# A change to a kernel

A Trainium2 kernel in raw Bass. Each change is traced through the code before it is run; then its result is given, and at the end why.

## The inputs

From the reference program:

~~~python
D_MODEL = 1024
BATCH = 1
SEQ = 2048
DEPTH = 1
DEC_BATCH = 8
DEC_SEQ = 16
PAST_LEN = 1024
CHUNK = 64
Q_BLOCK = 128
HD = 64
FOX_HEADS = 8
FOX_WIDTH = FOX_HEADS * HD
DIFF_HEADS = 4
DIFF_WIDTH = DIFF_HEADS * 2 * HD
N_BUCKETS = 32
MAX_DISTANCE = 128
NORM_EPS = 1e-6
SCALE = HD ** -0.5
NEG_INF = -1e30
_SIZES = (FOX_WIDTH, FOX_WIDTH, FOX_WIDTH, FOX_WIDTH, FOX_HEADS,
          DIFF_WIDTH, DIFF_WIDTH, DIFF_WIDTH, DIFF_WIDTH, D_MODEL, D_MODEL)
IN_WIDTH = sum(_SIZES)
SPLIT_POINTS = tuple(sum(_SIZES[:i + 1]) for i in range(len(_SIZES) - 1))
kernel_name = "fox_diffattn_gated_hybrid_stream_step"
_drawn_inputs = setup_inputs
def setup_inputs(seed: int = 0) -> dict:
    key = jax.random.key(seed)
    ks = jax.random.split(key, 24)
    nrm = lambda k, shape, s=1.0: jax.random.normal(k, shape, jnp.float32) * s
    return {
        "x_prompt": nrm(ks[0], (BATCH, SEQ, D_MODEL)),
        "x_sample": nrm(ks[1], (DEC_BATCH, DEC_SEQ, D_MODEL)),
        "cache_fox_k": nrm(ks[2], (DEPTH, DEC_BATCH, PAST_LEN, FOX_HEADS, HD)),
        "cache_fox_v": nrm(ks[3], (DEPTH, DEC_BATCH, PAST_LEN, FOX_HEADS, HD)),
        "cache_fox_logf": jax.nn.log_sigmoid(3.0 + nrm(ks[4], (DEPTH, DEC_BATCH, PAST_LEN, FOX_HEADS))),
        "cache_diff_k": nrm(ks[5], (DEPTH, DEC_BATCH, PAST_LEN, DIFF_HEADS, 2, HD)),
        "cache_diff_v": nrm(ks[6], (DEPTH, DEC_BATCH, PAST_LEN, DIFF_HEADS, 2 * HD)),
        "norm_in_g": 1.0 + nrm(ks[7], (DEPTH, D_MODEL), 0.05),
        "w_in": nrm(ks[8], (DEPTH, D_MODEL, IN_WIDTH), D_MODEL ** -0.5),
        "b_forget": 3.0 + nrm(ks[9], (DEPTH, FOX_HEADS), 0.5),
        "lambda_q1": nrm(ks[10], (DEPTH, HD), 0.1),
        "lambda_k1": nrm(ks[11], (DEPTH, HD), 0.1),
        "lambda_q2": nrm(ks[12], (DEPTH, HD), 0.1),
        "lambda_k2": nrm(ks[13], (DEPTH, HD), 0.1),
        "subln_g": 1.0 + nrm(ks[14], (DEPTH, 2 * HD), 0.05),
        "w_up_fox": nrm(ks[15], (DEPTH, FOX_WIDTH, D_MODEL), FOX_WIDTH ** -0.5),
        "w_up_diff": nrm(ks[16], (DEPTH, DIFF_WIDTH, D_MODEL), DIFF_WIDTH ** -0.5),
        "w_o": nrm(ks[17], (DEPTH, D_MODEL, D_MODEL), D_MODEL ** -0.5),
        "rel_bias": nrm(ks[18], (N_BUCKETS, DIFF_HEADS), 0.5),
        "final_norm_g": 1.0 + nrm(ks[19], (D_MODEL,), 0.05),
    }
def setup_inputs(seed=0):
    import zlib
    import numpy as np
    out = dict(_drawn_inputs(seed))
    spreads = {}
    factors = {'cache_fox_logf': 4.818, 'lambda_q1': 8.0, 'lambda_q2': 3.144, 'subln_g': 4.587}
    for name, (base, spread) in spreads.items():
        noise = np.random.default_rng([zlib.crc32(name.encode()), seed]).standard_normal(out[name].shape)
        drawn = base * np.exp(spread * noise) if base else spread * noise
        out[name] = __import__('jax').numpy.asarray(drawn.astype(out[name].dtype))
    for name, factor in factors.items():
        out[name] = (out[name] * factor).astype(out[name].dtype)
    return out
~~~

## The kernel

This version passes the check below. Parts that the changes do not touch are left out, as marked.

~~~python
import collections
import itertools
import math
from contextlib import ExitStack
import numpy as np
import concourse.bass as bass
from concourse import mybir
F32 = mybir.dt.float32
F32R = mybir.dt.float32r
BF16 = mybir.dt.bfloat16
ALU = mybir.AluOpType
ACT = mybir.ActivationFunctionType
AX = mybir.AxisListType
D_MODEL, SEQ, DEC_BATCH, DEC_SEQ, PAST = 1024, 2048, 8, 16, 1024
HD, FOX_HEADS, DIFF_HEADS = 64, 8, 4
WIDTH = 512
N_BUCKETS, MAX_DISTANCE = 32, 128
EPS = 1e-6
NEG = -1e30
LAMBDA_INIT = 0.8 - 0.6 * math.exp(-0.3 * 0)
P = 128
TOKENS = SEQ + DEC_BATCH * DEC_SEQ
TILES = TOKENS // P
PROMPT_TILES = SEQ // P
DK = D_MODEL // P
COL = dict(fq=0, fk=512, fv=1024, fz=1536, fl=2048, dq=2056, dk=2568, dv=3080, dz=3592, ga=4104, gb=5128)
def wait(eng, sem, value, passed):
    eng.wait_ge(sem, value)
    if not isinstance(value, int):
        eng.sem_inc(passed, 1)
class Scope:
    def __init__(self, nc, ctx, prefix, keep):
        self.nc, self.ctx, self.prefix, self.keep = nc, ctx, prefix, keep
    def sb(self, name, shape, dt=F32):
        return self.ctx.enter_context(self.nc.sbuf_tensor(self.prefix + name, shape, dt))
    def ps(self, name, shape, dt=F32):
        return self.ctx.enter_context(self.nc.psum_tensor(self.prefix + name, shape, dt))
    def sem(self, name):
        sem = self.nc.alloc_semaphore(name=self.prefix + name)
        self.keep.append(sem)
        return sem
PASSES = [[(0, 512), (512, 512)], [(0, 384), (384, 384), (768, 384)]]
PASS_COLS = [1024, 1152]
PASS_PROMPT = [7, 9]
PAIRS = [(0, 4), (1, 5, 2, 6, 3, 7)]
def qkv(kinds, fts):
    return [(kind, COL[("d" if ft >= 4 else "f") + kind] + ft % 4 * P, ft) for ft in fts for kind in kinds]
COLUMNS = [("f", COL["fl"], 0)] + qkv("qkv", PAIRS[0])
# ... lines 49 to 51 left out
NT = len(COLUMNS)
NG = 2 * NT
def project(nc, d, keep, link):
    s = Scope(nc, None, "p_", keep)
    KT, KEYS, SEQS = KEY_TILES_S, PAST + DEC_SEQ, 4
# ... lines 57 to 69 left out
    fl, ax, ex, u, dd, lf = ([None, None] for _ in range(6))
    with ExitStack() as late:
        late_s = Scope(nc, late, "s_", keep)
        sel = late_s.sb("sel", [P, 3 * HD + 1 + DEC_SEQ])
        o_rows, o_s = late_s.sb("o_rows", [P, P]), late_s.sb("o", [P, HD])
        q_bd, kT_new = late_s.sb("q_bd", [P, SEQS, 2, 2, DEC_SEQ]), late_s.sb("kT_new", [HD, 2, SEQS * DEC_SEQ])
        s_stat, coef = late_s.sb("stat", [P, 4]), late_s.sb("coef", [P, 8])
        lam_in, lam_prod = late_s.sb("lam_in", [P, 4, HD]), late_s.sb("lam_prod", [P, 2, HD])
        causal = sel[:, 3 * HD + 1:]
        with ExitStack() as later:
            t_ = Scope(nc, later, "t_", keep)
            for n, tensor in (("fl", fl), ("ax", ax), ("ex", ex), ("dd", dd)):
                tensor[1] = t_.sb(n + "1", [FOX_HEADS, PASS_COLS[1]])
            u[1], lf[1] = ax[1], ex[1]
        with ExitStack() as later:
            t_ = Scope(nc, later, "t_", keep)
            lfT, cum_hi = t_.sb("lfT", [FOX_HEADS, SEQ]), t_.sb("cum_hi", [FOX_HEADS, SEQ], F32R)
            cum = lfT
            cum_lo = lfT[:].bitcast(F32R)
    with ExitStack() as space:
        s.ctx = space
        x = s.sb("x", [P, 3, D_MODEL])
        xn = s.sb("xn", [P, 2, D_MODEL])
        gain = s.sb("gain", [P, D_MODEL])
        ident = s.sb("ident", [P, P])
        raw = s.sb("raw", [P, 2, DK, P])
        w_hi = [s.sb(f"w_hi{i}", [P, DK, P], F32R) for i in range(2)]
        w_lo = [s.sb(f"w_lo{i}", [P, DK, P], F32R) for i in range(2)]
        ev = s.sb("ev", [P, 2, PASS_COLS[1]])
        ev_hi, ev_lo = s.sb("ev_hi", [P, PASS_COLS[1]], F32R), s.sb("ev_lo", [P, PASS_COLS[1]], F32R)
        rows = s.sb("rows", [P, PASS_COLS[1]])
        stat = s.sb("stat", [P, 4, TILES])
        ms, root, rstd = stat[:, 0], stat[:, 1], stat[:, 2]
        eps, bias, one = stat[:, 3, 0:1], stat[0:FOX_HEADS, 3, 1:2], stat[0:P, 3, 2:3]
        lf_rows = s.sb("lf_rows", [P, PASS_PROMPT[1], FOX_HEADS])
        with ExitStack() as first:
            t_ = Scope(nc, first, "t_", keep)
            BH = DEC_BATCH * FOX_HEADS
            for n, tensor in (("fl", fl), ("ax", ax), ("ex", ex), ("u", u), ("dd", dd), ("lf", lf)):
                tensor[0] = t_.sb(n, [FOX_HEADS, PASS_COLS[0]])
            past = t_.sb("past", [P, KEY_TILES_S, DEC_BATCH, FOX_HEADS])
            line = t_.sb("line", [BH, PAST + DEC_SEQ])
            cumS = t_.sb("cumS", [BH, PAST + DEC_SEQ])
            rb = t_.sb("rb", [N_BUCKETS, DIFF_HEADS])
            rbw = t_.sb("rbw", [N_BUCKETS, DIFF_HEADS, P])
            hot = t_.sb("hot", [N_BUCKETS, 2, REL])
            wide = t_.sb("wide", [P, 2, DIFF_HEADS, REL])
            band = t_.sb("band", [P, 2, DIFF_HEADS, BAND])
        h_hi.append(s.sb("h_hi1", [P, DK, PASS_COLS[1]], F32R))
        h_lo.append(s.sb("h_lo1", [P, DK, PASS_COLS[1]], F32R))
        tab = s.ps("tab", [P, 3 * 512])
        turn = [s.ps(f"turn{i}", [P, 512]) for i in range(3)]
        acc = [s.ps(f"acc{i}", [P, 512]) for i in range(2)]
    yield
    const_in, eps_set = s.sem("const_in"), s.sem("eps_set")
    x_in = [s.sem(f"x_in{i}") for i in range(3)]
    squared, rooted, inverted, scaled = (s.sem(n) for n in ("squared", "rooted", "inverted", "scaled"))
    h_hi_out, h_lo_out = s.sem("h_hi_out"), s.sem("h_lo_out")
    turned, turn_taken = s.sem("turned"), s.sem("turn_taken")
    w_in_ = [s.sem(f"w_in{i}") for i in range(2)]
    hi_made, lo_made, summed = s.sem("hi_made"), s.sem("lo_made"), s.sem("summed")
    taken = {"act": s.sem("taken_act"), "dve": s.sem("taken_dve")}
    split_hi_made, split_lo_made, split_stored = s.sem("split_hi_made"), s.sem("split_lo_made"), s.sem("split_stored")
    stored = [s.sem(f"stored{i}") for i in range(2)]
    rows_made, rows_stored, f_summed = s.sem("rows_made"), s.sem("rows_stored"), s.sem("f_summed")
    F_LO = 32
    f_act, f_dve, lf_out, lf_stored = s.sem("f_act"), s.sem("f_dve"), s.sem("lf_out"), s.sem("lf_stored")
    past_turned, line_made, lf_in, nckS_stored = (s.sem(n) for n in (
        "past_turned", "line_made", "lf_in", "nckS_stored"))
    tables_in, rbw_made, wide_ready, wide_taken, scratch_out, band_in, band_masked, band_stored = (s.sem(n) for n in (
        "tables_in", "rbw_made", "wide_ready", "wide_taken", "scratch_out", "band_in", "band_masked", "band_stored"))
    cum_step, nck_stored = s.sem("cum_step"), s.sem("nck_stored")
    k_staged, k_in, k_turned = s.sem("k_staged"), [s.sem(f"k_in{i}") for i in range(2)], s.sem("k_turned")
    small_in, v_in, sel_in, set_made = s.sem("small_in"), s.sem("v_in"), s.sem("sel_in"), s.sem("set_made")
    scored, added, maxed, weighed = (s.sem(n) for n in ("scored", "added", "maxed", "weighed"))
    v_inverted, v_summed, o_rows_made, merged, o_made, o_stored = (s.sem(n) for n in (
        "v_inverted", "v_summed", "o_rows_made", "merged", "o_made", "o_stored"))
    finished = s.sem("finished")
    kind_of = lambda g: COLUMNS[g % NT][0]
    pass_of = lambda g: g // NT
    chunks = lambda g: PASSES[pass_of(g)]
    tiles_of = lambda p: PASS_COLS[p] // P
    evictor = lambda g: "act" if kind_of(g) in "qzg" else "dve"
    def events():
        out = [("X", 0), ("X", 1), ("LW", 0), ("X", 2), ("N", 0), ("N", 1), ("W", 0)]
        def head(t):
            return [("H", t, 0), ("H", t, 1)]
        for t in range(4):
            out.append(("X", t + 3))
            out += head(t)
            if t == 0:
                out.append(("LW", 1))
            if t < 3:
                out.append(("N", t + 2))
            if t == 2:
                out.append(("W", 1))
        out += head(4) + [("N", 5), ("M", 0, 0), ("X", 7), ("LW", 2), ("LW", 3), ("N", 6)] + head(5)
        out += [("V", 0, 0), ("N", 7), ("M", 1, 0)] + head(6) + [("V", 1, 0)] + head(7)
        out += [("M", 0, 1), ("V", 0, 1), ("W", 2), ("M", 1, 1), ("V", 1, 1), ("R", 1), ("S", 1)]
        side = collections.defaultdict(list)
        def at(g, c, *items):
            side[g, c].extend(items)
        at(2, 0, ("F", 0, 0), ("B0",))
        for i in range(8):
            at(2 + i // 2, i % 2, ("B1", i))
        at(2, 1, ("F", 0, 1))
        at(3, 0, ("F", 0, 2))
        at(4, 0, ("F", 0, 3))
        at(4, 1, ("F", 0, 4))
        at(6, 0, ("B2",))
        at(7, 0, ("C0", 0))
        at(7, 1, ("C0", 1))
        at(9, 0, ("C1",))
        at(10, 0, ("B3",))
        for i in range(4 * UNITS):
            at(8 + i // 2, i % 2, ("KS", i))
        for i in range(9):
            at(14 + 3 * i, 0, ("X", 8 + i))
            at(16 + 3 * i, 0, ("N", 8 + i))
            at(17 + 3 * i, 0, ("H", 8 + i, 0))
            at(17 + 3 * i, 1, ("H", 8 + i, 1))
        for i in range(5):
            at(NT + 1 + i, 0, ("F", 1, i))
        at(NT + 8, 0, ("C2",))
        at(NT + 10, 0, ("C3",))
        slot = lambda n: (NT + n // 3, n % 3)
        for n in range(UNITS):
            s0 = FIRST_SLOT + STRIDE * n
            at(*slot(max(s0 - 5, 0)), ("UK", n))
            at(*slot(max(s0 - 2, 0)), ("U", n))
            at(*slot(s0 + 1), ("UV", n))
            if n == 0:
                at(*slot(s0 + 2), ("UL",))
            for b in range(SEQS):
                at(*slot(s0 + b // 2), ("K", n, b))
            at(*slot(s0 + 4), ("Q", n))
            at(*slot(s0 + 6), ("E", n, 0))
            at(*slot(s0 + 7), ("E", n, 1), ("E", n, 2))
            at(*slot(s0 + 8), ("PV", n))
            at(*slot(s0 + 9), ("G", n))
        s0 = FIRST_SLOT + STRIDE * UNITS + 4
        for n, slot_events in enumerate(link["attention"]["head"]):
            at(*slot(s0 + n), *(("ATT", ev_) for ev_ in slot_events))
        for g in range(2, NG):
            for c in range(len(chunks(g))):
                out.append(("M", g, c))
                if c == 0:
                    if g + 1 < NG:
                        out.append(("W", g + 1))
                    if g + 2 < NG:
                        out.append(("LW", g + 2))
                out.append(("V", g, c))
                out += side[g, c]
            if kind_of(g) in "qk":
                out.append(("R", g))
            if kind_of(g) == "k":
                out.append(("SR", g))
            if kind_of(g) != "f":
                out.append(("S", g))
        return out
    UNITS, FIRST_SLOT, STRIDE = 16, 4, 7
    EVENTS = events()
    acc_at, taken_at, turn_at = {}, {}, {}
    n_taken = {"act": 0, "dve": 0}
    split_at, rows_at, rows_in = {}, {}, {}
    n_stored = [0, 0]
    stored_at = {}
    for ev_ in EVENTS:
        if ev_[0] == "M":
            acc_at[ev_[1:]] = len(acc_at)
        elif ev_[0] == "V":
            n_taken[evictor(ev_[1])] += 1
            taken_at[ev_[1:]] = n_taken[evictor(ev_[1])]
            if kind_of(ev_[1]) == "k":
                rows_in[ev_[1:]] = len(rows_in) + 1
        elif ev_[0] in ("H", "E") or ev_[:1] + ev_[2:] == ("F", 4):
            turn_at[ev_] = len(turn_at)
        elif ev_[0] == "R":
            split_at[ev_[1]] = len(split_at) + 1
        elif ev_[0] == "S":
            g = ev_[1]
            n = 0
            if kind_of(g) in "zg":
                n = 2 - pass_of(g)
            elif kind_of(g) == "q":
                n = 4 * (1 - pass_of(g))
            elif kind_of(g) == "k":
                n = 1 - pass_of(g)
            elif kind_of(g) == "v":
                n = 4 * (2 - pass_of(g))
            n_stored[g % 2] += 16 * n
            stored_at[g] = n_stored[g % 2]
        elif ev_[0] == "SR":
            rows_at[ev_[1]] = 64 * (sum(2 - pass_of(g) for g in rows_at) + 2 - pass_of(ev_[1]))
    acc_user = {n: g for g, n in acc_at.items()}
    rows_before = {}
    for g in rows_at:
        rows_before[g] = max([rows_at[o] for o in rows_at if o < g] + [0])
    last_chunk = lambda g: (g, len(chunks(g)) - 1)
    OP = 1152
    PASS0 = max(acc_at[a] for a in acc_at if a[0] < NT) + 1
    S_SMALL, S_V, S_K = 16 * 12, 16 * 2, 16 * 2
    def unit(n):
        return n // 2, n % 2, n // 2 >= 4
    def cache(name, n):
        ft, g, diff = unit(n)
        src = d[("cache_diff_" if diff else "cache_fox_") + name][0]
        src = src.rearrange("b n h m e -> b n (h m e)" if diff and name == "k" else "b n h e -> b n (h e)")
        return src[g * SEQS:(g + 1) * SEQS].rearrange("b n c -> (b n) c")[:, ft % 4 * P:ft % 4 * P + P]
    def n_added(n):
        return sum(2 if unit(i)[2] else 3 for i in range(n))
    by_half = lambda keys: keys.rearrange("p (k h r) -> p h k r", h=2, r=32)
    by_bank = lambda keys: keys.rearrange("p (h k r) -> p h k r", h=2, r=32)
    def x_rows(t):
        if t == 7:
            return d["x_sample"].rearrange("b t m -> (b t) m")
        tile = t if t < 7 else t - 1
        return d["x_prompt"][0, tile * P:(tile + 1) * P, :]
    def h_cols(t):
        p = t // 8 if t < 8 else 1
        at = t if p == 0 else t - 8
        return p, slice(at * P, (at + 1) * P)
    def prompt_cols(p):
        return slice(0, 7 * P) if p == 0 else slice(7 * P, SEQ)
    def store_rows(sp, g, made, done):
        kind, p, ft = kind_of(g), pass_of(g), COLUMNS[g % NT][2]
        name, n_p = ("diff_" if ft >= 4 else "fox_") + kind, PASS_PROMPT[p] * P
        for i in range(4):
            part, col = slice(32 * i, 32 * i + 32), ft % 4 * P + 32 * i
            sp.dma_start(d[name + "_p"][prompt_cols(p), col:col + 32].rearrange("(t r) c -> r t c", r=32),
                         made[part, 0:n_p].rearrange("r (t c) -> r t c", c=32)).then_inc(done, 16)
            if p == 0:
                sp.dma_start(d[name + "_s"][:, col:col + 32].rearrange("(t r) c -> r t c", r=32),
                             made[part, n_p:n_p + P].rearrange("r (t c) -> r t c", c=32)).then_inc(done, 16)
    def sync(sp):
        for ev_ in EVENTS:
# ... lines 306 to 413 left out
            elif what == "UK":
                n = ev_[1]
                if n == 0:
# ... lines 417 to 421 left out
                    sp.wait_ge(summed, PASS0)
                    sp.wait_ge(k_staged, 16 * 4 * UNITS)
                for b in range(SEQS):
                    if n:
                        sp.wait_ge(k_turned, 2 * (SEQS * (n - 1) + b + 1))
                    sp.dma_start(k_raw[:, b].rearrange("p t j c -> p (t j c)"), d["kS"][n, :, b * PAST:(b + 1) * PAST]).then_inc(k_in[b // 2], 16)
            elif what == "KS":
                n, part = ev_[1] // 4, ev_[1] % 4
                h, m = part // 2, part % 2
# ... lines 431 to 471 left out
            elif what == "G":
# ... lines 473 to 476 left out
                sp.dma_start(d["oT"][ft, :, at:at + SEQS * DEC_SEQ], o_s[:]).then_inc(o_stored, 16)
        sp.wait_ge(o_stored, 16 * UNITS)
        for n in range(2):
            sp.wait_ge(stored[n], n_stored[n])
# ... lines 481 to 491 left out
    def quiet(eng):
        eng.wait_ge(o_stored, 16 * UNITS)
        eng.wait_ge(nck_stored, 32)
    def evict(eng, g, c):
# ... lines 496 to 503 left out
        at, n = chunks(g)[c]
# ... lines 505 to 609 left out
    def vector(dve):
# ... lines 611 to 614 left out
        for ev_ in EVENTS:
# ... lines 616 to 718 left out
            elif what == "Q":
                n = ev_[1]
                diff = unit(n)[2]
                dve.wait_ge(small_in, S_SMALL * (n + 1))
                if not diff:
                    tail = add[:, PAST:KEYS]
                    nc.vector.tensor_tensor(tail, tail, causal, ALU.add).then_inc(added, 1)
# ... lines 726 to 773 left out
    def tensor(pe):
        pe.wait_ge(const_in, 48)
        def turn_slot(ev_):
            n = turn_at[ev_]
            if n >= 3:
                pe.wait_ge(turn_taken, n - 2)
            return turn[n % 3]
        for ev_ in EVENTS:
# ... lines 782 to 818 left out
            elif what == "ATT":
                if ev_[1] == ("I", 3):
                    pe.wait_ge(o_made, UNITS)
                    pe.wait_ge(turn_taken, len(turn_at))
                link["attention"]["tensor"](pe, [ev_[1]])
# ... lines 824 to 896 left out
MERGE_N = 384
MERGE_EVEN = 5
MERGE_LAST = TOKENS - MERGE_EVEN * MERGE_N
N_DIFF = 4
STAGED = 8
def merge(nc, d, keep, link):
    s = Scope(nc, None, "e_", keep)
    N = MERGE_N
    HALF = D_MODEL // 2
# ... lines 906 to 913 left out
    with ExitStack() as space:
# ... lines 915 to 932 left out
        U = [[s.ps(f"U{i}{j}", [P, 512]) for j in range(2)] for i in range(2)]
# ... lines 934 to 950 left out
    CH = MERGE_EVEN + 1
# ... lines 952 to 954 left out
    ROWS = [(c, tt) for c in range(CH) for tt in range(rows_of(c))]
    row_at = {r: n for n, r in enumerate(ROWS)}
    WEIGHTS = [(h, k) for h in range(2) for k in range(DK)]
    NW = len(WEIGHTS)
    NH = NW // 2
    def y_step(c, j):
        out = [("Y", c, j), ("LY", c, j + 2) if j < 6 else ("LG", c, j - 6)]
        if j in (0, 1):
            out.append(("SQ", c, 2 + j))
        if j:
            out.append(("YL", c, j - 1))
        if j == 7:
            out.append(("YL", c, 7))
        return out
# ... lines 969 to 986 left out
    def events():
        out = []
        split = [[("W", n) for n in range(NH, NH + 4)], [("W", n) for n in range(NH + 4, NW)] + [("WO", 0), ("WO", 1)]]
        split += [[("WO", n) for n in range(a, b)] for a, b in ((2, 5), (5, 7), (7, 10), (10, 12), (12, 14), (14, 16))]
        closing = []
        def close():
            if closing:
                out.append(closing.pop(0))
        for c in range(CH):
            for dt in range(DK):
                out.append(("U", c, dt))
                if c == 0:
                    for kind, n in split[dt]:
                        out.append((kind, n))
                        if kind == "W" and n < NH + 4:
                            out.append(("LO", n - NH))
                        elif kind == "WO" and n + 4 < 2 * DK:
                            out.append(("LO", n + 4))
                    if dt == 7:
                        out += [("LX", 0, 0), ("LX", 0, 1)]
                if c + 1 < CH and dt < N_DIFF:
                    out.append(("LD", c + 1, dt))
                if c + 1 < CH and dt in (2, 4):
                    out.append(("SQ", c + 1, dt // 2 - 1))
                if c + 1 < CH and dt in (4, 6):
                    out.append(("MN", c + 1, dt // 2 - 2))
                out.append(("M", c, dt))
                if dt:
                    out.append(("ML", c, dt - 1))
                if dt == 7:
                    out.append(("ML", c, 7))
                close()
                if dt + 2 < DK:
                    out.append(("LG", c, dt + 2))
                elif c + 1 < CH:
                    out.append(("LY", c + 1, dt + 2 - DK))
            slots = [(tt, h) for tt in range(rows_of(c)) for h in range(2)]
            j = 0
            for n, (tt, h) in enumerate(slots):
                out.append(("O", c, tt, h))
                close()
                if c + 1 < CH:
                    if n in (2, 3):
                        out.append(("MN", c + 1, n))
                    while j < min(8, [2, 4, 5, 6, 7, 8][n]):
                        out += y_step(c + 1, j)
                        j += 1
                out.append(("RA", c, tt, h))
                if h == 1:
                    closing += [("RB", c, tt), ("RC", c, tt)]
        while closing:
            close()
        return out
    EARLY = early()
    EVENTS = events()
    Y_KIND = [("d", 0), ("d", 1), ("f", 0), ("f", 1), ("d", 2), ("f", 2), ("d", 3), ("f", 3)]
# ... lines 1043 to 1050 left out
    def up_part(parts, n):
        h, k = WEIGHTS[n]
        return parts[h][:, k, :]
    def staged(n):
        if n % STAGED < 4:
            return wo_slot(n)
        return link["v0"][:, n % 4 * 4:n % 4 * 4 + 4, :].rearrange("p a n -> p (a n)")
    def wo_slot(n):
        return x[:, n % 4 // 2, n % 2 * 512:n % 2 * 512 + 512]
    def x_rows(c, tt):
        if c == MERGE_EVEN and tt == 1:
            return d["x_sample"].rearrange("b t m -> (b t) m"), d["y_sample"]
        cut = slice(c * N + tt * P, c * N + tt * P + P)
        return d["x_prompt"][0, cut, :], d["y_prompt"][cut, :]
# ... lines 1065 to 1140 left out
    def finish(pool):
        for n in range(2):
            pool.wait_ge(x_out[n], 16 * len(ROWS[n::2]))
# ... lines 1144 to 1339 left out
KEY_TILES_S = PAST // P
BAND = 2 * P
REL = 3 * P
def relative_buckets():
    rel = np.arange(REL) - (BAND - 1)
    nb = N_BUCKETS // 2
    exact = nb // 2
    n = np.abs(rel)
    ratio = np.log(np.maximum(n, 1).astype(np.float32) / np.float32(exact))
    large = exact + (ratio / np.float32(math.log(MAX_DISTANCE / exact)) * np.float32(nb - exact)).astype(np.int32)
    bucket = np.where(rel > 0, nb, 0) + np.where(n < exact, n, np.minimum(large, nb - 1))
    table = np.zeros((N_BUCKETS, REL), np.float32)
    table[bucket, np.arange(REL)] += 1
    table[nb - 1] -= 1
    return np.stack([table, table[:, ::-1]], axis=1).copy()
QUERIES = 4 * P
BLOCKS = SEQ // QUERIES
CHUNK_KEYS = 1024
def prompt_attention(nc, d, keep, link):
    s = Scope(nc, None, "a_", keep)
    MAPS = 2
    FT = 8
    pair_of = lambda f: f // 2 + 4 * (f % 2)
    ROW_C = HD + 2
    E_SLOTS, W_SLOTS = 6, 3
# ... lines 1365 to 1396 left out
        sa = [s.ps(f"sa{i}", [P, CHUNK_KEYS]) for i in range(2)]
        cT = s.ps("cT", [P, 512])
        op = s.ps("op", [P, QUERIES])
        sb_ = [s.ps(f"sb{m}", [P, QUERIES]) for m in range(MAPS)]
    yield
    maps_in = [[s.sem(f"maps_in{f}{m}") for m in range(MAPS)] for f in range(2)]
    side_in, v_in = ([s.sem(f"{n}{f}") for f in range(2)] for n in ("side_in", "v_in"))
    const_in, const_set = s.sem("const_in"), s.sem("const_set")
    ones_set, causal_set = [s.sem(f"ones_set{f}") for f in range(2)], s.sem("causal_set")
    a_scored, a_maxed, a_summed = s.sem("a_scored"), s.sem("a_maxed"), s.sem("a_summed")
    f_dve, f_act, c_turned = s.sem("f_dve"), s.sem("f_act"), s.sem("c_turned")
    c_in = [s.sem(f"c_in{i}") for i in range(2)]
    b_scored, e_made, w_made, multiplied = (s.sem(n) for n in ("b_scored", "e_made", "w_made", "multiplied"))
    a_biased, b_biased = s.sem("a_biased"), s.sem("b_biased")
    e_masked, e_added, ones_made = s.sem("e_masked"), s.sem("e_added"), s.sem("ones_made")
    totalled, total_out, total_logged, o_guessed, o_step, o_divided, op_taken = (s.sem(n) for n in (
        "totalled", "total_out", "total_logged", "o_guessed", "o_step", "o_divided", "op_taken"))
    o_made = s.sem("o_made")
    stored = [s.sem(f"stored{i}") for i in range(2)]
    NB = FT * BLOCKS
    A_UNITS = []
    B_UNITS = []
    for b in range(NB):
        Q = b % BLOCKS
        for t in range(4):
            for m in range(MAPS):
                for c in range(1 + Q // 2):
                    A_UNITS.append((b, m, t, c))
        B_UNITS += [(b, kt) for kt in range(4 * Q + 4)]
    NA, NU = len(A_UNITS), len(B_UNITS)
    NUF = NU // FT
    is_diff = lambda b: b // BLOCKS % 2 == 1
    n_sums = list(itertools.accumulate([0] + [is_diff(a[0]) for a in A_UNITS]))
    n_added = list(itertools.accumulate([0] + [not is_diff(b) and kt > 0 for b, kt in B_UNITS]))
    n_total = list(itertools.accumulate([0] + [not is_diff(b) for b in range(NB)]))
    on_edge = lambda b, kt: not is_diff(b) and kt >= 4 * (b % BLOCKS)
    n_edge = list(itertools.accumulate([0] + [on_edge(b, kt) for b, kt in B_UNITS]))
    n_diff = list(itertools.accumulate([0] + [is_diff(b) for b, kt in B_UNITS]))
    a_width = lambda a: min(CHUNK_KEYS, (4 * (a[0] % BLOCKS) + a[2] + 1) * P - CHUNK_KEYS * a[3])
    a_first = {b: min(i for i, a in enumerate(A_UNITS) if a[0] == b) for b in range(NB)}
    a_last = {b: max(i for i, a in enumerate(A_UNITS) if a[0] == b) for b in range(NB)}
    b_first = {b: min(i for i, u in enumerate(B_UNITS) if u[0] == b) for b in range(NB)}
    b_last = {b: max(i for i, u in enumerate(B_UNITS) if u[0] == b) for b in range(NB)}
    two = lambda b: b % BLOCKS >= 2
    def banded(a):
        b, m, t, c = a
        tile = 4 * (b % BLOCKS) + t
        first = max((tile - 1) * P, c * CHUNK_KEYS)
        end = c * CHUNK_KEYS + a_width(a)
        return (end - first, first - (tile - 1) * P) if is_diff(b) and first < end else None
    n_biased = list(itertools.accumulate([0] + [banded(a) is not None for a in A_UNITS]))
    in_band = lambda b, kt: is_diff(b) and kt >= 4 * (b % BLOCKS) - 1
    n_band = list(itertools.accumulate([0] + [in_band(b, kt) for b, kt in B_UNITS]))
    dve_at, act_at = {}, {}
    for b in range(NB):
        for step in ((["min", "gap", "scale", "add"] if is_diff(b) else ["min"]) if two(b) else []) + ["const", "hi", "lo"]:
            dve_at[b, step] = len(dve_at) + 1
        for step in ((["exp"] if two(b) else []) + ["ln"] if is_diff(b) else []):
            act_at[b, step] = len(act_at) + 1
    def side_total(f):
        return 96 * (f // 2 + 1)
    LEAD = 9
    ONES_AT = 12
    STEP = 300
    a_work = list(itertools.accumulate([0] + [a_width(unit) + STEP for unit in A_UNITS]))
    RATE = 1.04 * a_work[NA] / NU
    FINISH = ["X", 0, 1, 2, None, None, 3]
    def events():
        head = [[] for _ in range(HEAD_FIRST + HEAD_SLOTS)]
        head[0] += [("I", 0)]
        for n, (m, part) in enumerate(HIGH):
            head[1 + n] += [("LM", 0, m, part)]
        head[4] += [("LS", 0)]
        for n, (m, part) in enumerate(CROSS):
            head[6 + 2 * n] += [("LM", 0, m, part)]
        head[HEAD_FIRST - 2] += [("I", 2)]
        head[22] += [("LV", 0)]
        head[HEAD_FIRST] += [("I", 3)]
        out, finish = [], []
        summed = set()
        def close(to, step):
            to.append(step)
            if step[0] == "F" and step[2] == 3:
                to.append(("F", step[1], 4))
        for n in range(HEAD_SLOTS):
            two_ = [2 * n, 2 * n + 1]
            head[HEAD_FIRST + n] += [("A", a) for a in two_]
            head[HEAD_FIRST + n] += [("X", a) for a in two_ if a + 1 < 2 * HEAD_SLOTS]
            if finish:
                close(head[HEAD_FIRST + n], finish.pop(0))
            b = A_UNITS[two_[1]][0]
            if two_[1] == a_last[b]:
                finish += [("F", b, step) for step in (2, 3)]
        done = 2 * HEAD_SLOTS
        def pass_a(until):
            nonlocal done
            while done < until:
                b = A_UNITS[done][0]
                if done == a_first[b]:
                    while any(step[0] == "F" and step[1] <= b - 2 for step in finish):
                        stages(1)
                out.append(("A", done))
                if done > a_first[b] and done - 1 not in summed:
                    out.append(("X", done - 1))
                if done == a_last[b]:
                    finish.extend(("X", done) if n == "X" else ("F", b, n) for n in FINISH)
                done += 1
                yield
        def stages(n):
            for _ in range(n):
                if finish:
                    step = finish.pop(0)
                    if step[-1] is not None:
                        close(out, step)
        def target(u):
            need = max([a_work[a_last[x] + 1] - RATE * max(0, b_first[x] - LEAD - u) for x in range(2, NB)
                        if b_first[x] - LEAD >= u] + [0])
            return next(n for n in range(NA + 1) if a_work[n] >= need)
        def multiply(u):
            b = B_UNITS[u][0]
            if u == b_last[b] and not is_diff(b):
                out.append(("SUM", b))
            out.append(("V", u))
            if u == b_last[b]:
                out.append(("O", b))
        out.append(("I", 1))
        for u in range(NU):
            b, kt = B_UNITS[u]
            f = b // BLOCKS
            if u == b_first[b] and b % BLOCKS == 1 and 2 <= f + 1 < FT:
                out += [("L", f + 1, 0), ("L", f + 1, 1)]
            if u == ONES_AT:
                out.append(("ONES",))
            if in_band(b, kt) and done and is_diff(A_UNITS[done - 1][0]) and done - 1 not in summed and done - 1 != a_last[A_UNITS[done - 1][0]]:
                out.append(("X", done - 1))
                summed.add(done - 1)
            out += [("B", u), ("E", u)]
            if u >= 1:
                out.append(("W", u - 1))
            if u >= 2:
                out.append(("R", u - 2))
            share = pass_a(target(u))
            if not finish:
                next(share, None)
            stages(1)
            if u >= 2 and is_diff(B_UNITS[u - 2][0]):
                multiply(u - 2)
            elif u >= 3 and u % 2:
                multiply(u - 3)
                multiply(u - 2)
            for _ in share:
                stages(1)
            if b // BLOCKS == FT - 1:
                out += [("MERGE", ev) for ev in link["merge"]["early"].get(u - b_first[NB - BLOCKS], [])]
        out.append(("W", NU - 1))
        multiply(NU - 2)
        multiply(NU - 1)
        return head, out
    HEAD_FIRST, HEAD_SLOTS = 12, 15
    HIGH = [(m, n) for m in range(MAPS) for n in (4, 5)]
    CROSS = [(m, n) for m in range(MAPS) for n in range(4)]
    HEAD, EVENTS = events()
    bank_before = {}
    latest = {}
    for ev_ in [e_ for slot in HEAD for e_ in slot] + EVENTS:
        if ev_[0] == "SUM":
            bank_before[ev_] = latest["turn"]
            latest["sum"] = ev_[1]
        elif ev_[0] == "F" and ev_[2] == 3:
            if "sum" in latest:
                bank_before[ev_] = latest["sum"]
            latest["turn"] = ev_[1]
    def valid(u):
        b, kt = B_UNITS[u]
        return slice(max(0, kt - 4 * (b % BLOCKS)) * P, QUERIES)
    def banks(width):
        if width <= 512:
            return [(0, width)]
        return [(0, width // 2), (width // 2, width // 2)]
    def scores_of(a):
        width = a_width(A_UNITS[a])
        if width <= 512:
            return sa[a % 2][:, 0:width]
        return sa[a % 2][:].rearrange("p (b n) -> p b n", b=2)[:, :, 0:width // 2]
    def sync(sp, events):
        def load_side(f):
            z = f % 2
            if f % 2:
                for layout in range(2):
                    sp.dma_start(band[:, layout, :], d["band"][layout, f // 2]).then_inc(side_in[z], 16)
            else:
                if f == 0:
                    sp.wait_ge(ones_set[0], 4)
                for m in range(MAPS):
                    sp.dma_start(k2[z][m][HD:HD + 2, :].bitcast(F32), d["nck"][f + m]).then_inc(side_in[z], 16)
        def load_map(f, m, n):
            z, hi, lo = f % 2, slice(0, HD), slice(HD, P)
            rows = slice(m * HD, (m + 1) * HD)
            tensor, part, x = ((q1, hi, "q_hi"), (k1, hi, "k_lo"), (q1, lo, "q_lo"), (k1, lo, "k_hi"),
                               (q2, hi, "q_hi"), (k2, hi, "k_hi"))[n]
            done = side_in[z] if n >= 4 else maps_in[z][m]
            sp.dma_start(tensor[z][m][part, :].bitcast(F32), d[x][pair_of(f), rows, :]).then_inc(done, 16)
        def load_v(f):
            z = f % 2
            vsrc, col = d["diff_v_p"] if f % 2 else d["fox_v_p"], f // 2
            if f >= 2:
                sp.wait_ge(multiplied, (f - 1) * NUF)
            sp.dma_start(v[z][:], vsrc.rearrange("(t p) n -> p t n", p=P)
                         [:, :, col * P:(col + 1) * P]).then_inc(v_in[z], 16)
        def load(f):
            load_side(f)
            for m, n in HIGH + CROSS:
                load_map(f, m, n)
            load_v(f)
        for ev in events:
            if ev == ("I", 0):
                sp.dma_start(ident[:], d["ident"]).then_inc(const_in, 16)
                for n, name in enumerate(("lambda_q1", "lambda_k1", "lambda_q2", "lambda_k2")):
                    sp.dma_start(lam_in[:, n, :], d[name].to_broadcast([P, HD])).then_inc(const_in, 16)
            elif ev[0] == "MERGE":
                link["merge"]["sync"](sp, [ev[1]])
            elif ev[0] == "LS":
                load_side(ev[1])
            elif ev[0] == "LM":
                load_map(*ev[1:])
            elif ev[0] == "LV":
                load_v(ev[1])
            elif ev == ("I", 1):
                load(1)
            elif ev[0] == "L" and ev[2] == 0:
                f = ev[1]
                sp.wait_ge(b_scored, (f - 1) * 2 * NUF)
                load(f)
            elif ev[0] == "O":
                b = ev[1]
                f, Q = b // BLOCKS, b % BLOCKS
                if is_diff(b):
                    sp.wait_ge(o_made, b + 1 - n_total[b + 1])
                else:
                    sp.wait_ge(o_divided, n_total[b + 1])
                sp.dma_start(d["oT"][pair_of(f), :, Q * QUERIES:(Q + 1) * QUERIES], o[:, b % 2, :]).then_inc(stored[b % 2], 16)
    def gpsimd(pool, events):
        for ev in events:
            if ev == ("I", 0):
                for m in range(MAPS):
                    nc.gpsimd.memset(k2[0][m][HD:HD + 4, :].bitcast(F32), 1.0).then_inc(ones_set[0], 1)
                    nc.gpsimd.memset(q2[0][m][HD:HD + 4, :].bitcast(F32), 1.0).then_inc(ones_set[0], 1)
                pool.wait_ge(ones_set[0], 4)
                nc.gpsimd.memset(ones[:], 1.0).then_inc(ones_made, 1)
                nc.gpsimd.memset(causal[:], 0.0).then_inc(causal_set, 1)
                pool.wait_ge(causal_set, 1)
                nc.gpsimd.affine_select(out=causal[:, 0], in_=causal[:, 0], compare_op=ALU.is_ge, fill=NEG, base=0,
                                        pattern=[[-1, P]], channel_multiplier=1).then_inc(causal_set, 1)
            elif ev == ("ONES",):
                pool.wait_ge(e_masked, n_edge[ONES_AT])
                for m in range(MAPS):
                    nc.gpsimd.memset(k2[1][m][HD:HD + 4, :].bitcast(F32), 1.0).then_inc(ones_set[1], 1)
                    nc.gpsimd.memset(q2[1][m][HD:HD + 4, :].bitcast(F32), 1.0).then_inc(ones_set[1], 1)
                pool.wait_ge(ones_set[1], 4)
                for m in range(MAPS):
                    nc.gpsimd.memset(k2[1][m][HD:HD + 2, :].bitcast(F32), 0.0).then_inc(ones_set[1], 1)
                pool.wait_ge(ones_set[1], 6)
            elif ev[0] == "MERGE":
                link["merge"]["gpsimd"](pool, [ev[1]])
            elif ev[0] == "O" and not is_diff(ev[1]):
                b = ev[1]
                pool.wait_ge(op_taken, n_total[b + 1])
                pool.wait_ge(e_masked, n_edge[b_last[b] + 1])
                pool.wait_ge(total_out, n_total[b + 1])
                pool.wait_ge(o_guessed, n_total[b + 1])
                n, now = 3 * n_total[b], o[:, b % 2, :]
                nc.gpsimd.tensor_tensor(now, now, o_inv[:], ALU.mult).then_inc(o_step, 1)
                pool.wait_ge(o_step, n + 1)
                nc.gpsimd.tensor_scalar(now, now, -1.0, 2.0, ALU.mult, ALU.add).then_inc(o_step, 1)
# ... lines 1671 to 1684 left out
            elif ev[0] == "F" and ev[2] == 4:
                b = ev[1]
                f, Q = b // BLOCKS, b % BLOCKS
                pool.wait_ge(f_dve, dve_at[b, "lo"])
                for m in range(MAPS):
# ... lines 1690 to 1692 left out
    def scalar(act, events):
        for ev in events:
# ... lines 1695 to 1698 left out
            elif ev == ("I", 2):
# ... lines 1700 to 1703 left out
                nc.scalar.activation(lam[:, 3:4], lam[:, 1:2], ACT.Exp).then_inc(const_set, 1)
            elif ev[0] == "SUM":
                b = ev[1]
                act.wait_ge(totalled, n_total[b + 1])
# ... lines 1708 to 1714 left out
                nc.scalar.activation(o_inv[:], o_inv[:], ACT.Exp, scale=-1.0).then_inc(o_guessed, 1)
            elif ev[0] == "O" and not is_diff(ev[1]):
                b = ev[1]
                act.wait_ge(multiplied, b_last[b] + 1)
                if n_total[b]:
                    act.wait_ge(o_divided, n_total[b])
# ... lines 1721 to 1759 left out
    def vector(dve, events):
        for ev in events:
# ... lines 1762 to 1774 left out
            elif ev[0] == "A":
# ... lines 1776 to 1778 left out
                if banded(A_UNITS[ev[1]]):
                    n, at = banded(A_UNITS[ev[1]])
                    if (m, c) == (0, 0):
                        dve.wait_ge(side_in[1], side_total(b // BLOCKS))
                    b0, n_b = banks(a_width(A_UNITS[ev[1]]))[-1]
                    end = n_b + (512 if b0 else 0)
# ... lines 1785 to 1790 left out
            elif ev[0] == "F":
# ... lines 1792 to 1799 left out
                elif ev[2] == 1 and two(b) and is_diff(b):
# ... lines 1801 to 1804 left out
                    nc.vector.tensor_tensor(scaled_sum[:, 0, :], gap[:, 0, :], gap[:, 1, :], ALU.add).then_inc(f_dve, 1)
                elif ev[2] == 2 and not is_diff(b):
                    if b:
                        dve.wait_ge(c_turned, b)
                    if not two(b):
                        dve.wait_ge(a_maxed, a_last[b] + 1)
                    top = nm[:, 0, :] if two(b) else nmax[:, z, 0, :]
# ... lines 1812 to 1825 left out
            elif ev[0] == "E" and in_band(*B_UNITS[ev[1]]):
                u = ev[1]
                t0 = B_UNITS[u][1] - 4 * (B_UNITS[u][0] % BLOCKS)
                lo, hi = max(t0, 0) * P, min(t0 + 2, 4) * P
                if t0 <= 0:
                    dve.wait_ge(side_in[1], side_total(B_UNITS[u][0] // BLOCKS))
                for m in range(MAPS):
                    dve.wait_ge(b_scored, 2 * u + m + 1)
                    nc.vector.tensor_tensor(sb_[m][:, lo:hi], sb_[m][:, lo:hi], band[:, 1, lo - t0 * P:hi - t0 * P],
                                            ALU.add).then_inc(b_biased, 1)
            elif ev[0] == "W" and is_diff(B_UNITS[ev[1]][0]):
# ... lines 1837 to 1840 left out
                nc.vector.scalar_tensor_tensor(w[:, u % W_SLOTS, cols], e[:, u % E_SLOTS, 1, cols], lam[:, 5:6],
                                               e[:, u % E_SLOTS, 0, cols], ALU.mult, ALU.add).then_inc(w_made, 1)
            elif ev[0] == "R" and not is_diff(B_UNITS[ev[1]][0]) and B_UNITS[ev[1]][1] > 0:
                u = ev[1]
                b, kt = B_UNITS[u]
# ... lines 1846 to 1860 left out
            elif ev[0] == "O":
                b = ev[1]
                if is_diff(b):
                    dve.wait_ge(multiplied, b_last[b] + 1)
                    if b >= 2:
                        dve.wait_ge(stored[b % 2], b // 2 * 16)
                    nc.vector.tensor_copy(o[:, b % 2, :], op[:]).then_inc(o_made, 1)
    def tensor(pe, events):
        def scores_a(a):
            b, m, t, c = A_UNITS[a]
            f, tile = b // BLOCKS, 4 * (b % BLOCKS) + t
            z = f % 2
            if (b % BLOCKS, t, c) == (0, 0, 0):
                if is_diff(b):
                    pe.wait_ge(maps_in[z][m], 64 * (f // 2 + 1))
# ... lines 1876 to 1884 left out
            for half, (b0, n_b) in enumerate(banks(a_width(A_UNITS[a]))):
# ... lines 1886 to 1889 left out
                for kt in range(tile + 1):
                    at = kt * P - k0
                    if not is_diff(b) and kt == tile and 0 <= at < n_b:
                        adds.append((slice(at, at + P), causal[:, 0]))
                high = (q2[z][m][0:ROW_C, qs], k2[z][m][0:ROW_C, k0:k0 + wide])
# ... lines 1895 to 1897 left out
                else:
                    last = nc.tensor.matmul(out, *high, start=True, stop=not adds)
                    for cols, msk in adds:
                        last = nc.tensor.matmul(out[:, cols], ident16[:], msk, start=False, stop=True)
            last.then_inc(a_scored, 1)
        def scores_b(u):
            b, kt = B_UNITS[u]
            f, Q = b // BLOCKS, b % BLOCKS
            z = f % 2
            if u == b_first[b] and Q == 0:
# ... lines 1908 to 1922 left out
        def product(u):
            b, kt = B_UNITS[u]
            z, Q = b // BLOCKS % 2, b % BLOCKS
            if is_diff(b):
                pe.wait_ge(w_made, n_diff[u + 1])
            else:
                pe.wait_ge(e_made, 2 * u + 2)
                if on_edge(b, kt):
                    pe.wait_ge(e_masked, n_edge[u + 1])
            if kt == 0 and b % BLOCKS == 0:
                pe.wait_ge(v_in[z], 16 * (b // BLOCKS // 2 + 1))
            if kt == 0 and b and is_diff(b - 1):
                pe.wait_ge(o_made, b - n_total[b])
# ... lines 1936 to 1946 left out
        for ev in events:
# ... lines 1948 to 1958 left out
            elif ev[0] == "V":
                product(ev[1])
            elif ev[0] == "SUM":
                b = ev[1]
                n = n_total[b] % 2
                pe.wait_ge(ones_made, 1)
                pe.wait_ge(f_dve, dve_at[bank_before[ev], "lo"])
                pe.wait_ge(e_added, n_added[b_last[b] + 1])
                for m in range(MAPS):
                    last = nc.tensor.matmul(cT[m * HD:(m + 1) * HD, :], ones[:], run[:, n, m, :], start=True, stop=True)
# ... lines 1969 to 1975 left out
    def finish(sp):
        for n in range(2):
            sp.wait_ge(stored[n], 16 * (NB // 2))
    def pair_done(sp):
        sp.wait_ge(b_scored, (FT - 1) * 2 * NUF)
        sp.wait_ge(multiplied, (FT - 1) * NUF)
    def first_stored(sp):
        sp.wait_ge(stored[0], 16 * ((NB - BLOCKS) // 2 + 1))
    def scores_free(pe):
        pe.wait_ge(a_summed, n_sums[NA])
    def done(eng):
        eng.wait_ge(multiplied, NU)
        eng.wait_ge(o_made, NB - n_total[NB])
        eng.wait_ge(o_divided, n_total[NB])
        eng.wait_ge(f_dve, dve_at[NB - 1, "lo"])
        for n in range(2):
            eng.wait_ge(stored[n], 16 * (NB // 2))
# ... lines 1993 to 1995 left out
def sample_rows():
    out = np.zeros((P, 3 * HD + 1 + DEC_SEQ), np.float32)
    for r in range(P):
        b, m, t = r // 32, r // DEC_SEQ % 2, r % DEC_SEQ
        out[r, m * HD + b * DEC_SEQ + t] = 1
        out[r, 2 * HD + b * DEC_SEQ + t] = 1
        out[r, 3 * HD] = m
        out[r, 3 * HD + 2 + t:] = NEG
    return out
SCRATCH = dict(q_hi=(8, P, SEQ), q_lo=(8, P, SEQ), k_hi=(8, P, SEQ), k_lo=(8, P, SEQ),
# ... lines 2006 to 2009 left out
INPUTS = ["x_prompt", "x_sample", "cache_fox_k", "cache_fox_v", "cache_fox_logf", "cache_diff_k", "cache_diff_v",
          "norm_in_g", "w_in", "b_forget", "lambda_q1", "lambda_k1", "lambda_q2", "lambda_k2", "subln_g",
          "w_up_fox", "w_up_diff", "w_o", "rel_bias", "final_norm_g"]
OUTPUTS = [("y_prompt", (SEQ, D_MODEL), (1, SEQ, D_MODEL)), ("y_sample", (P, D_MODEL), (DEC_BATCH, DEC_SEQ, D_MODEL))]
# ... lines 2014 to 2019 left out
def attend(nc, d, keep):
    link = {}
    with ExitStack() as ctx:
# ... lines 2023 to 2025 left out
        ctx.enter_context(nc.sbuf_tensor("shared", [P, 16 * D_MODEL], F32))
# ... lines 2027 to 2029 left out
        after = next(second)
        before = next(first)
        block = ctx.enter_context(nc.Block())
        @block.sync
        def _(sp):
            before["sync"](sp)
            link["attention"]["sync"](sp, after["rest"])
            after["finish"](sp)
            link["merge"]["sync"](sp, last["rest"])
        @block.gpsimd
        def _(pool):
            before["gpsimd"](pool)
            link["attention"]["gpsimd"](pool, after["rest"])
            link["merge"]["gpsimd"](pool, last["rest"])
            last["finish"](pool)
        @block.scalar
        def _(act):
            before["scalar"](act)
            link["attention"]["scalar"](act, after["rest"])
            link["merge"]["scalar"](act, last["rest"])
        @block.vector
        def _(dve):
            before["vector"](dve)
            link["attention"]["vector"](dve, after["rest"])
            link["merge"]["vector"](dve, last["rest"])
        @block.tensor
        def _(pe):
            before["tensor"](pe)
            link["attention"]["tensor"](pe, after["rest"])
            link["merge"]["tensor"](pe, last["rest"])
def hybrid_step(nc, d):
    keep = []
    attend(nc, d, keep)
    nc.clear_and_free_semaphores(keep)
    nc.all_engine_barrier()
def kernel(**inputs):
# ... lines 2066 to 2072 left out
    d = {name[3:]: nc.dram_tensor(name, a.shape, mybir.dt.from_np(a.dtype), kind="ExternalInput").ap()
         for name, a in arrays.items()}
    for name, shape, _ in OUTPUTS:
        d[name] = nc.dram_tensor(f"out_{name}", shape, F32, kind="ExternalOutput").ap()
    for name, shape in SCRATCH.items():
        d[name] = nc.dram_tensor(f"scratch_{name}", shape, F32, kind="Internal").ap()
# ... lines 2079 to 2082 left out
~~~

## The check

Each version is built for the chip and then run in the instruction-level simulator with its race detector on. The run must end, and the outputs must be finite and agree with the reference within bounds. A version can fail by a data race, a semaphore race, a deadlock, NaN or inf, wrong values, a read of memory that it has not written, or a refusal by the build. The simulator fills memory that was never written with NaN and refuses most reads of bytes that still belong to an earlier tile.

## Change 1, to the kernel above

~~~diff
--- before.py
+++ after.py
@@ -182,7 +182,7 @@
         at(9, 0, ("C1",))
         at(10, 0, ("B3",))
         for i in range(4 * UNITS):
-            at(8 + i // 2, i % 2, ("KS", i))
+            at(4 + 27 * i // (4 * UNITS), i % 2, ("KS", i))
         for i in range(9):
             at(14 + 3 * i, 0, ("X", 8 + i))
             at(16 + 3 * i, 0, ("N", 8 + i))
@@ -1509,12 +1509,14 @@
                     if step[-1] is not None:
                         close(out, step)
         def target(u):
+            if u < 6:
+                return 2 * HEAD_SLOTS + u + 1
             need = max([a_work[a_last[x] + 1] - RATE * max(0, b_first[x] - LEAD - u) for x in range(2, NB)
                         if b_first[x] - LEAD >= u] + [0])
             return next(n for n in range(NA + 1) if a_work[n] >= need)
         def multiply(u):
             b = B_UNITS[u][0]
-            if u == b_last[b] and not is_diff(b):
+            if u == b_last[b] and not is_diff(b) and b % BLOCKS < BLOCKS - 1:
                 out.append(("SUM", b))
             out.append(("V", u))
             if u == b_last[b]:
@@ -1546,13 +1548,15 @@
                 multiply(u - 2)
             for _ in share:
                 stages(1)
+            if b % BLOCKS == 0 and kt == 3 and b and not is_diff(b - 1):
+                out.append(("SUM", b - 1))
             if b // BLOCKS == FT - 1:
                 out += [("MERGE", ev) for ev in link["merge"]["early"].get(u - b_first[NB - BLOCKS], [])]
         out.append(("W", NU - 1))
         multiply(NU - 2)
         multiply(NU - 1)
         return head, out
-    HEAD_FIRST, HEAD_SLOTS = 12, 15
+    HEAD_FIRST, HEAD_SLOTS = 11, 16
     HIGH = [(m, n) for m in range(MAPS) for n in (4, 5)]
     CROSS = [(m, n) for m in range(MAPS) for n in range(4)]
     HEAD, EVENTS = events()
~~~

### Trace

1. The hunks.
   - KS placement moves from `8 + i // 2` to `4 + 27 * i // (4 * UNITS)`. This touches sync-queue copies into `kS` and semaphore `k_staged`.
   - `target(u)` gets fixed values for u < 6, which sets how many A units are issued early.
   - `multiply` no longer emits `("SUM", b)` for the last block of a fox pair. The event is emitted in the main loop, at kt == 3 of the following block. This touches `cT`, `run`, `totalled`, `total_out` and `bank_before`.
   - `HEAD_FIRST, HEAD_SLOTS` go from 12, 15 to 11, 16. The head then issues 32 A units, not 30. This touches `sa`, `nm`, `nmax`, `f_dve` and `a_maxed`.

2. KS. i=0 gives g=4, i=2 gives (4,0), i=3 gives (5,1), i=4 gives (5,0), and i=63 gives 4+26=30. Issue order is now not ascending in i. Does a wait rely on that order? The printed consumer is `sp.wait_ge(k_staged, 16 * 4 * UNITS)`, a wait for the full total of 1024, and all 64 events are still emitted. The first UK sits at slot 0, which is g=NT. The column widths total one forget column, 24 qkv, 8 z and 16 gate tiles; on that count NT is 49, above 30. The full count closes the order question; the KS body is partly left out.

3. Head geometry. HEAD has 11+16=27 entries, as 12+15 did, so its last attention slot is unchanged. `head[22]` exists. CROSS fills slots 6 to 20, and `I 2` moves to slot 9 with `I 3` at 11. The `I 3` handler on PE still waits `o_made` for UNITS and `turn_taken` for all turns, so early PSUM reuse is held on that engine.

4. A units in the head. Blocks Q=0 and Q=1 have 4·2·1=8 units each; Q=2 has 4·2·2=16. So b=0 is 0..7, b=1 is 8..15, b=2 is 16..31, and b=3 starts at 32. With 15 slots the head ended at unit 29, inside b=2. With 16 slots it ends at 31, which is `a_last[2]`.

5. Which finish steps does b=2 receive? In the head loop at n=15, `two_[1] == a_last[b]` is true, so only `("F", b, step) for step in (2, 3)` is appended. `pass_a` starts with `done = 2 * HEAD_SLOTS`, now 32, so it never sees done == 31 and never extends `finish` with `FINISH`. FINISH would have supplied X, 0, 1, 2, 3. For b=0 and b=1 the short list suffices, because `two(b)` is false. For b=2, `two(b)` is 2 >= 2, true. Thus `("F", 2, 0)` is emitted nowhere.

6. X of unit 31 is also lost: the head demands `a + 1 < 2 * HEAD_SLOTS`, 32 < 32 false, and `pass_a` at done=32 has `done > a_first[3]`, 32 > 32 false. Since `n_sums` counts only diff blocks, `a_summed` expects nothing for this fox unit; that count stays balanced.

7. Does step 0 matter for a fox block? `dve_at` allots `["min"]` to every fox block with `two(b)`: b=0 takes 1..3, b=1 takes 4..6, b=2 has min=7, const=8, hi=9, lo=10. Step 1 is restricted to diff. Step 2 waits `a_maxed` only when not `two(b)` and takes `top = nm[:, 0, :]`, so the two-chunk minimum must come from step 0. Its body is left out, but no other emitted step for b=2 fits.

8. Follow the count. Before F 2 2, `f_dve` stands at 6. Without min, three increments give 9, while GPSIMD's F 2 4 does `pool.wait_ge(f_dve, dve_at[b, "lo"])`, value 10. A later block's increment may satisfy that one falsely. The rest of step 2's body is left out; any vector wait there on min (7) or const (8) stops at 6 or 7. In any case every later total is one short: `done` waits `dve_at[NB - 1, "lo"]`, which can never be reached. If no wait stands before `nm` is read, F 2 2 reads an `nm` that nothing has written, since b=2 is the first block with `two`.

9. `target`: values 33..38 for u=0..5 exceed done=32 by one and rise by one, below NA=384. Legal.

10. The moved SUM. For b=3 it follows `("O", 3)` in the list, and GPSIMD's O waits `total_out` and `o_guessed`. PE and ScalarE reach SUM later on their own queues; whether a GPSIMD F 4 behind that O is needed first depends partly on left-out waits. Left open; it occurs after step 8's fault.

11. Forecast. The missing F step for b=2 is certain on every schedule and is met at the first main-loop finish. A same-engine read of `nm` after its minimum needs a wait, as the Trainium skill says the VectorE drain does not make read-after-write safe, so VectorE most likely blocks on `f_dve` before reading `nm`. Deadlock is expected; an unwritten read of `nm` is the lesser alternative.

Verdict before the run: it deadlocks (chance of passing: 4 in 100).

### Result

The version read memory that it had not written, or went out of bounds.

~~~text
RuntimeError: Attempt to read data for sbuf tensor a_nm (id: 78) accessed memory that's potentially conflicting with
  - a_lam_prod (line 35, 
~~~

## Trying a fix

Trace step 5 found it: the head's short list leaves out ("F", 2, 0) when block 2 ends at unit 31. The message's a_nm, id 78, is then read unwritten; step 7 names the reader. a_lam_prod is the conflicting tensor, its line 35 cut short. The head must queue FINISH.

~~~diff
--- before.py
+++ after.py
@@ -1487,5 +1487,6 @@
             b = A_UNITS[two_[1]][0]
             if two_[1] == a_last[b]:
-                finish += [("F", b, step) for step in (2, 3)]
+                steps = FINISH if two(b) else (2, 3)
+                finish += [("X", two_[1]) if step == "X" else ("F", b, step) for step in steps]
         done = 2 * HEAD_SLOTS
         def pass_a(until):
~~~

The leftover list gives X 31 and F 2 0 at u = 0, F 2 1 and F 2 2 at u = 1, and F 2 3 with F 2 4 at u = 3, before SUM 0 at u = 5. X 31 precedes unit 33, which reuses sa[1], and every dve_at count is produced. The main risk is the moved SUM: GPSIMD's O of block 3 comes two units earlier, and waits in left-out bodies could close a cycle. Chance of passing: 77 in 100.

The patched version passed the check.

The run confirms that queuing `FINISH` for block 2 from the head closes the fault; on a chip it was not run. The patch cures it: the missing minimum and the lost X event of unit 31 are queued again, and every hunk of the change stays. The moved SUM, the forecast's main risk over left-out waits, passed. By the printed lines, setting `HEAD_FIRST, HEAD_SLOTS` back to 12, 15 would also restore the minimum, at the cost of that hunk; this was not run.

## Why change 1 failed

The rule comes from the check's own text: most reads of bytes that still belong to an earlier tile are refused.

Before the change the head's 15 slots ended at unit 29, so unit 31 passed through `pass_a`, which queued the whole of `FINISH` for block 2.

A chip would be harmed (not run): the minimum is never computed, and from block 2 on `f_dve` stays below the totals that GPSIMD awaits through `dve_at[b, "lo"]`.

The trace in hindsight. Steps 4 to 7 hold. Step 11 and the verdict chose the wrong symptom. Step 8 named both outcomes, and its counts hold; then step 11 said "VectorE most likely blocks on `f_dve` before reading `nm`". That assumed an unprinted wait, drawn from the Trainium skill's warning that a same-engine read after a write needs one.

The printed step-2 code shows only `dve.wait_ge(c_turned, b)` and an `a_maxed` wait under `if not two(b)`; neither waits for the minimum. The rest of that step, with the instruction that reads `top`, is left out, so only the run shows that no wait stopped the read. The late totals, including `dve_at[NB - 1, "lo"]`, are real shortages but come after ("F", 2, 2), which `stages(1)` emits at u=0 in the failing version. On the printed lines alone the unwritten read is met first.

Step 10 left the moved SUM open. The patched version keeps that move and passed.

To carry over. When a change moves the boundary between a prologue with a shortened finish list and a main loop, check whether a block that needs the full list now ends in the prologue. If its producer step vanishes, find which comes first on the reading engine: the first read of that buffer, or a wait for a semaphore total that now falls short. Treat a wait that might stand in left-out lines as unknown, not as likely.
